# A change to a kernel

A Trainium2 kernel in raw Bass. Each change is traced through the code before it is run; then its result is given, and at the end why.

## The inputs

From the reference program:

~~~python
D_MODEL = 1024
BATCH = 1
SEQ = 256
DEPTH = 2
DEC_BATCH = 8
DEC_SEQ = 4
PAST_LEN = 256
PAGE_SIZE = 128
HEAD_DIM = 64
N_HEADS_A = D_MODEL // HEAD_DIM
MOBA_BLOCK = 256
MOBA_TOPK = 3
MOBA_QCHUNK = 128
DIL_GROUPS = ((128, 1), (512, 4), (2048, 16))
N_GROUPS_B = len(DIL_GROUPS)
N_HEADS_B = D_MODEL // (2 * HEAD_DIM)
W_MAX = max(w for w, _ in DIL_GROUPS)
ROT_DIM = HEAD_DIM // 4
ROPE_THETA = 500000.0
ATTN_SCALE = HEAD_DIM ** -0.5
D_FF = 2816
N_EXPERTS = 8
TOP_K = 2
D_FF_EXPERT = 3584
MOE_BLOCK = 128
N_A_LAYERS = DEPTH // 2
N_B_LAYERS = DEPTH - N_A_LAYERS
N_DENSE = (DEPTH + 1) // 2
N_MOE = DEPTH // 2
RMS_EPS = 1e-6
kernel_name = 'yoco_moba_dilated_moe_step'
~~~

The reference program's inputs, by name, type and shape:

~~~text
x_prompt: float32 [1, 256, 1024]
x_sample: float32 [8, 4, 1024]
cache_a_k: float32 [1, 20, 128, 16, 64]
cache_a_v: float32 [1, 20, 128, 16, 64]
cache_b_k: float32 [8, 256, 8, 64]
cache_b_v: float32 [8, 256, 8, 64]
page_table: int32 [8, 2]
norm_attn_a: float32 [1, 1024]
w_qkv_a: float32 [1, 1024, 3072]
qnorm_a: float32 [1, 64]
knorm_a: float32 [1, 64]
w_o_a: float32 [1, 1024, 1024]
norm_kv_b: float32 [1024]
w_kv_b: float32 [1024, 1024]
knorm_b: float32 [64]
norm_attn_b: float32 [1, 1024]
w_q_b: float32 [1, 1024, 1536]
qnorm_b: float32 [1, 64]
w_o_b: float32 [1, 512, 1024]
norm_ffn: float32 [2, 1024]
w_gu_dense: float32 [1, 1024, 5632]
w_down_dense: float32 [1, 2816, 1024]
w_router: float32 [1, 1024, 8]
w_gu_moe: float32 [1, 8, 1024, 7168]
w_down_moe: float32 [1, 8, 3584, 1024]
~~~

## The kernel

This version passes the check below. Parts that the changes do not touch are left out, as marked.

~~~python
import concourse.bass as bass
from concourse import mybir
from contextlib import ExitStack
F32 = mybir.dt.float32
F32R = mybir.dt.float32r
I32 = mybir.dt.int32
ALU = mybir.AluOpType
ACT = mybir.ActivationFunctionType
AXX = mybir.AxisListType.X
AXXY = mybir.AxisListType.XY
P = 128
D = 1024
KD = D // P
SEQ = 256
NSEQ, QLEN = 8, 4
NSAMP = NSEQ * QLEN
# ... lines 17 to 20 left out
DH = 64
# ... lines 22 to 24 left out
NE = 8
# ... lines 26 to 30 left out
TB = [(0, P), (P, P), (2 * P, NSAMP)]
# ... lines 32 to 37 left out
CAP, NG = 96, 3
HALF_W = (512, 384)
# ... lines 40 to 48 left out
for _name, _n in (("ident", P), ("headsum", 32), ("headspread", P), ("featsum", P), ("cos", T), ("sin", T), ("before", P),
                  ("ones", P), ("slots", P), ("expert", NE * 3), ("over", 2 * NE * 2), ("row0", 3 * NE), ("extra", NE), ("fold", NE),
# ... lines 51 to 69 left out
def build_program(nc, io):
    ctx = ExitStack()
    with ctx:
# ... lines 73 to 75 left out
        def sem(name):
            if name not in named:
                named[name] = ctx.enter_context(nc.semaphore(name))
            return named[name]
# ... lines 80 to 85 left out
        xT = sb("xT", [P, KD, T])
# ... lines 87 to 94 left out
        def con(name, rows=P):
            a, b = CONST[name]
            return cst[0:rows, a:b]
# ... lines 98 to 112 left out
        def attention(tag, nh, ng, nmask, off):
# ... lines 114 to 123 left out
            b["vraw"] = [in_raw(o, 1024, 2) if r else at(f"vraw{i}_{tag}", o, [P, 2, 512])[:, :, :] for i, (r, o) in enumerate(off["vraw"])]
            b["keys"] = [(in_raw(o, 4 * T, 1)[:, 0] if r else at(f"keys{i}_{tag}", o, [P, 4 * T])[:, :]).rearrange("p (b c n) -> p b c n", b=9, c=4)
                         for i, (r, o) in enumerate(off["keys"])]
# ... lines 127 to 163 left out
        def score_unit(b, k, g):
            t = next(i for i, js in enumerate(b["of"]) if k in js)
            first, n = b["of"][t][0], len(b["of"][t])
            return b["ng"] * first + n * g + k - first
# ... lines 168 to 177 left out
        def masked_place(b, unit):
            return next(i + 1 for i, (k, g) in enumerate(masked_order(b)) if score_unit(b, k, g) == unit)
        def masked_count(b, k):
            return max(i + 1 for i, (kk, _) in enumerate(masked_order(b)) if kk == k)
# ... lines 182 to 201 left out
        xtok = at("xtok", 0, [P, 3, D])
        act = at("act", 36864, [P, NG, 32 * KE])
        pm4 = at("pm4", 47616, [P, 3, NG, P])
        pmt4 = at("pmt4", 52224, [P, NG, T])
        sg = at("sg", 58368, [P, NG, 512])
        xg = at("xg", 64512, [P, NG, 32 * KD])
        out_rows = at("out_rows", 70656, [P, NG, 256])
        htok = at("htok", 12288, [P, 3, D])
        mixed = [at("mixed0", 12288, [P, 3, D]), at("mixed1", 24576, [P, 3, D])]
        zeros = at("zeros", 92928, [P, NG, 256])
        am = at("am", 78848, [P, NG, 512])
        pm = at("pm", 86016, [P, 3, P])
        xgs = at("xgs", 89088, [P, D])
        out_toks = at("out_toks", 73728, [P, D])
        rw = sb("rw", [P, KD, NE])
# ... lines 217 to 224 stand in the diff
        rowf = at("rowf", 93184, [P, 4, 3])
        rowi = at("rowi", 93312, [P, 4, 3], I32)
        mst = at("mst", 95264, [P, 3, 8])
        ovf = at("ovf", 95360, [P, 12, 2 * NE])
        tabf = at("tabf", 96128, [P, 16])
        tab = at("tab", 96192, [P, 16], I32)
        h_rows = nc.dram_tensor("h_rows", (NBLK + 1, CAP, D), F32, kind="Internal").ap()
        o_rows = nc.dram_tensor("o_rows", (NBLK + 1, CAP, D), F32, kind="Internal").ap()
        h_flat, o_flat = (x.rearrange("b s d -> (b s) d") for x in (h_rows, o_rows))
# ... lines 234 to 241 left out
        psum = ctx.enter_context(nc.psum_tensor("psum", [P, 8, 512], F32))
        ps = [psum[:, i, :] for i in range(8)]
# ... lines 244 to 267 left out
        def split_hi(eng, p, size):
# ... lines 269 to 271 left out
            nc.scalar.activation(whi[:, p % SPL, 0:size], raw[:, p % RAW, 0:size], ACT.Copy).then_inc(hi_ready, 1)
# ... lines 273 to 322 left out
        def key_load(eng, b, n, pages=None):
# ... lines 324 to 329 left out
            elif b["keys_after"][slot] is not None:
                eng.wait_ge(pieces_split, last_piece(b, b["keys_after"][slot]) + 1)
            if b is A:
# ... lines 333 to 360 left out
        def _(eng):
            eng.dma_start(cst[:, G0:NCONST], io["const"][:, G0:NCONST]).then_inc(sem("gains_loaded"), 16)
            eng.dma_start(xT[:, 0:KD // 2, :], io["xT"][:, 0:KD // 2, :]).then_inc(sem("x_loaded"), 16)
            eng.dma_start(xT[:, KD // 2:KD, :], io["xT"][:, KD // 2:KD, :]).then_inc(sem("x_rest"), 16)
# ... lines 365 to 414 left out
            def expert_loads(n, e, e_next, h_next, last=False):
                for q in range(RING, PER if last else PER + RING):
                    eng.wait_ge(pieces_used, PER * n + PRE + q - RING + 1)
                    expert_load(n, q, e if q < PER else e_next)
                    if q == RING + 2:
                        eng.wait_ge(sem("out_copied"), n + 1)
                        eng.dma_start(block_rows(o_rows, n), out_toks[0:CAP, :])\
                            .then_inc(sem("last_stored" if last else "out_stored"), 16)
                    if q == 20 and not last:
                        eng.wait_ge(sem("rows_moved"), 96)
                        eng.wait_ge(sem("xg_ready"), n + 1)
# ... lines 426 to 430 left out
            eng.wait_ge(sem("route_ready"), 3)
            over = entry(slice(T_N, T_N + 1), OVER)
            expert_loads(NE - 2, NE - 2, entry(slice(T_E, T_E + 1), NE - 1), entry(slice(T_H, T_H + 1), NBLK - 1))
            with eng.If(over == 0):
                expert_loads(NE - 1, NE - 1, None, None, last=True)
            with eng.Else():
# ... lines 437 to 441 left out
                expert_loads(OVER + NE - 1, NE - 1, None, None, last=True)
            for i in range(6):
                c, half = i // 2, i % 2
                t0, w = TB[c]
# ... lines 446 to 450 left out
        def _(eng):
            eng.dma_start(pgt[0:1, :], io["page_table"]).then_inc(sem("pages_loaded"), 16)
            eng.wait_ge(sem("x_loaded"), 16)
            for k in range(POOL_SQ):
                if k == KD // 2:
                    eng.wait_ge(sem("x_rest"), 16)
                nc.gpsimd.tensor_tensor(sq[:, k], xT[:, k], xT[:, k], ALU.mult).then_inc(sem("x_squared"), 1)
            eng.wait_ge(sem("pages_loaded"), 16)
            def cosine(b, r):
                eng.wait_ge(sem(f"gained_{b['tag']}"), r + 1)
                nc.gpsimd.tensor_tensor(b["dest"][r], b["gained"][r % 4], con("cos"), ALU.mult).then_inc(sem(f"waved_{b['tag']}"), 1)
            def sine(b, r):
                eng.wait_ge(sem(f"shuffled_{b['tag']}"), r + 1)
                nc.gpsimd.tensor_tensor(sq[:, 5 + r % 3], sq[:, 5 + r % 3], con("sin"), ALU.mult).then_inc(sem(f"waved_{b['tag']}"), 1)
# ... lines 465 to 512 left out
            def norm_add(tag, before):
                for k in range(1, KD):
                    if k == 1:
                        eng.wait_ge(sem("norm_squared"), norm_count(tag, 0) - POOL_SQ)
                    else:
                        eng.wait_ge(sem("norm_added"), before + k - 1)
# ... lines 519 to 586 left out
            eng.wait_ge(sem("rows_ready"), 6)
            eng.wait_ge(sem("route_ready"), 2)
            for c in range(3):
                w = TB[c][1]
                for i in range(2):
                    nc.gpsimd.indirect_dma_start(h_flat, bass.IndirectOffsetOnAxis(ap=rowi[0:w, i, c:c + 1], axis=0),
                                                 htok[0:w, c, :], None).then_inc(sem("rows_moved"), 16)
# ... lines 594 to 602 left out
        def _(eng):
# ... lines 604 to 617 left out
            def norm_total(tag, added):
                eng.wait_ge(sem("norm_added"), added)
                nc.tensor.matmul(ps[NORM_BANK[tag]][:, 0:T], con("featsum"), sq[:, 0], start=True, stop=True).then_inc(sem("norm_summed"), 1)
# ... lines 621 to 682 left out
            def turn_values(b, v):
# ... lines 684 to 689 left out
                for t0, n in TB:
                    ins = nc.tensor.transpose(ps[V_BANKS[v % 2]][0:n, t0:t0 + P], b["vT"][:, v, t0:t0 + n], con("ident"))
                ins.then_inc(sem(f"vtok_turned_{tg}"), 1)
            def attend(b):
# ... lines 694 to 696 left out
                def bank_free(k, g):
# ... lines 698 to 704 left out
                    elif ng == 1:
# ... lines 706 to 732 left out
                def turn_probs(k, kind):
# ... lines 734 to 750 left out
                    for c in range(2):
                        nc.tensor.transpose(bank[:, c * P:(c + 1) * P], p[:, c * P:(c + 1) * P], con("ident"))
                    w = P if kind == P_ else NSAMP
                    nc.tensor.transpose(bank[0:w, 2 * P:3 * P], p[:, 2 * P:2 * P + w], con("ident")).then_inc(sem(f"pt_turned_{tg}"), 1)
                def pair_values(ks, j):
# ... lines 756 to 762 left out
                    for c, t0, n in ((0, 0, 2 * P), (1, P, P)):
                        for i in range(2):
                            h = 2 * j + i
                            ins = nc.tensor.matmul(pv_out(b, j)[64 * i:64 * i + 64, t0:t0 + n], b["vtok"][:, c, h * DH:(h + 1) * DH],
# ... lines 767 to 769 left out
                def sample_values(k, z):
# ... lines 771 to 778 left out
                    for s in range(4):
                        n = 4 * z + s
                        slot = n % b["vring"]
                        for half in range(2):
                            for c in range(4):
                                at_ = 2 * P * s + P * half + 32 * c
                                ins = nc.tensor.matmul(out_bank[32 * c:32 * c + 32, 0:P], b["sblk"][:, at_:at_ + 32],
                                                       b["vraw"][slot][:, half, c * P:(c + 1) * P], start=False, stop=s == 3 and half == 1)
                        ins.then_inc(sem(f"spv_done_{tg}"), 1)
                pick = con("ident").rearrange("p (j s h q) -> p h s j q", j=4, s=4, h=2)
# ... lines 789 to 798 left out
                for t in range(n + lag + 2):
# ... lines 800 to 802 left out
                    elif kind == S_:
# ... lines 804 to 814 left out
                    elif kind2 == S_:
# ... lines 816 to 821 left out
            def router(part):
# ... lines 823 to 825 left out
                for c in range(4):
                    ins = nc.tensor.matmul(ps[6][32 * c:32 * c + 32, 0:T], rwg[:, 4 * part + c], xT[:, 4 * part + c], start=part == 0, stop=part == 1)
                if part == 1:
                    ins.then_inc(sem("routed"), 1)
            def residual(p0, tiles, tag, b, early=False):
                kn, xh, xl, tg = b["nj"], b["ohi"], b["olo"], b["tag"]
                per, groups = tiles[1], kn // 4
                first = 4 * (groups - 1)
                for m in range(2) if early else range(KD):
# ... lines 835 to 841 left out
                    for k in range(first) if early else range(first if m < 2 else 0, kn):
# ... lines 843 to 882 left out
            for m in range(KD):
                for part in range(2):
# ... lines 885 to 889 left out
                    elif part == 0:
# ... lines 891 to 900 left out
            residual(P_WOB, tiles_wob, "wob", B)
            def turn_rows(src, bank, i):
                half, c = i % 2, i // 2
                t0, w = TB[c]
                for u in range(4):
                    ins = nc.tensor.transpose(ps[bank][0:w, u * P:(u + 1) * P], src[:, 4 * half + u, t0:t0 + w], con("ident"))
                return ins
            def turn_gained(i):
# ... lines 909 to 922 stand in the diff
            ins.then_inc(sem("logits_turned"), 1)
            eng.wait_ge(sem("norm_added"), ROW_ADD + KD - 1)
# ... lines 925 to 944 stand in the diff
                for c, (t0, w) in enumerate(TB):
                    if c == 2:
                        eng.wait_ge(sem("y_added"), 2)
                    for r in range(NG):
                        for j in range(4):
                            row = slice(32 * j, 32 * j + 32)
                            ins = nc.tensor.matmul(ps[j + 4 * (c % 2)][0:w, 0:256], pmt4[row, r, t0:t0 + w],
                                                   out_rows[row, r, :], start=r == 0, stop=r == NG - 1)
                    ins.then_inc(sem("scattered"), 1)
            def one_hot_turn(r):
                if r == 0:
                    eng.wait_ge(sem("one_hot"), 2)
                if r == 2:
                    eng.wait_ge(sem("pmt_copied"), 1)
                for c, (t0, w) in enumerate(TB):
                    ins = nc.tensor.transpose(ps[(6, 7, 6)[r]][:, t0:t0 + w], pm4[0:w, c, r, :], con("ident", w)[:, 0:w])
                ins.then_inc(sem("one_hot_turned"), 1)
            def gather():
                eng.wait_ge(sem("one_hot"), 1)
                for c, (t0, w) in enumerate(TB):
# ... lines 965 to 994 stand in the diff
                        eng.wait_ge(sem("gated_up"), 6 * n + NG)
                    gate_or_up(n, q)
                    if last and q == 8:
                        eng.wait_ge(sem("out_copied"), n + 1)
                        one_hot_turn(0)
                        one_hot_turn(1)
                    if last and q == 11:
                        one_hot_turn(2)
                kk = 0
                for dq in range(EXP_DN):
                    q = EXP_GU + dq
                    take_expert(n, q)
                    if dq == 0:
                        eng.wait_ge(sem("act_ready"), 6 * n + NG)
                        eng.wait_ge(sem("out_copied"), n + 1)
                        if last:
                            eng.wait_ge(sem("pmt_copied"), NG)
                    for k in range(DN_CHUNKS[dq]):
                        if kk == 16:
                            eng.wait_ge(sem("act_ready"), 6 * n + 2 * NG)
                        for r in range(NG):
                            for j in range(4):
                                ins = nc.tensor.matmul(ps[6 + r // 2][32 * j:32 * j + 32, 256 * (r % 2):256 * (r % 2) + 256], act[:, r, 32 * kk:32 * kk + 32],
                                                       wexp[:, q % RING, k * D + 256 * j:k * D + 256 * j + 256],
                                                       start=kk == 0 and r != 1, stop=kk == KE - 1, skip_group_check=r < 2)
# ... lines 1020 to 1029 stand in the diff
            eng.wait_ge(sem("route_ready"), 3)
            over = eng.value_load(tab[0:1, T_N:T_N + 1], min_val=0, max_val=OVER)
            with eng.If(over == 0):
                expert(NE - 1, last=True)
                scatter()
            with eng.Else():
                with eng.Fori(0, OVER) as t:
                    expert(t + NE - 1)
                    expert_begin(t + NE)
                expert(OVER + NE - 1, last=True)
                scatter()
        @block.scalar
        def _(eng):
# ... lines 1043 to 1049 left out
            eps = con("eps")
            def square(k):
                nc.scalar.activation(sq[:, k], xT[:, k], ACT.Square).then_inc(sem("norm_squared"), 1)
# ... lines 1053 to 1055 left out
            def norm_hi(name, k, dst):
                nc.scalar.activation(dst[:, k], xT[:, k], ACT.Copy, scale=gain(name, k)).then_inc(sem("norm_hi_ready"), 1)
            def project(b, tiles, gains):
                nrot, nt, tg = b["nrot"], b["nrot"] + b["nv"], b["tag"]
                for m in range(nt):
                    if m % 2 == 0:
                        split_upto(b["pieces"] + m // 2 + 2)
                    if m < nrot:
# ... lines 1064 to 1070 left out
                        nc.scalar.activation(b["gained"][m % 4], ps[m % 4][:, 0:T], ACT.Copy, scale=gains(m))\
# ... lines 1072 to 1078 left out
            def copy_values(b, v):
# ... lines 1080 to 1084 left out
                nc.scalar.activation(b["vtok"][:, 0:2, v * P:(v + 1) * P], bank[:, 0:2 * P].rearrange("p (c n) -> p c n", c=2), ACT.Copy)
                nc.scalar.activation(b["vtok"][0:NSAMP, 2, v * P:(v + 1) * P], bank[0:NSAMP, 2 * P:3 * P], ACT.Copy)\
                    .then_inc(sem(f"vtok_done_{tg}"), 1)
            def attend(b):
                tg, nj, ng = b["tag"], b["nj"], b["ng"]
                def copy_probs(k, kind, u):
                    eng.wait_ge(sem(f"pt_turned_{tg}"), k + 1)
                    if kind == P_:
                        if u >= 4:
                            eng.wait_ge(sem(f"pv_done_{tg}"), u - 3)
                        nc.scalar.activation(b["pt"][:, u % 4, :], pt_bank(b, k)[:, 0:384], ACT.Copy).then_inc(sem(f"pt_copied_{tg}"), 1)
                        return
                    if u == 0:
                        eng.wait_ge(sem("sblk_cleared"), 1 if b is A else 2)
# ... lines 1099 to 1101 left out
                    nc.scalar.activation(b["spn"][0:NSAMP, :], pt_bank(b, k)[0:NSAMP, 2 * P:3 * P], ACT.Copy)
                    nc.scalar.activation(blk, pt_bank(b, k)[:, 0:2 * P].rearrange("p (k s x) -> p s k x", s=4, x=8), ACT.Copy)\
                        .then_inc(sem(f"pt_copied_{tg}"), 1)
                def exp(k, kind, u):
                    if k >= b["ps"] and ng == 1:
                        eng.wait_ge(sem(f"pt_turned_{tg}"), k - b["ps"] + 1)
# ... lines 1108 to 1110 left out
                    if kind == P_:
                        eng.wait_ge(sem(f"maxed_{tg}"), u + 1)
                        st = b["st"][:, u % 4]
                        for i, (lo, hi) in enumerate(((0, P), (P, 384))):
# ... lines 1115 to 1120 left out
                def normalise(k, u):
# ... lines 1122 to 1124 left out
                    nc.scalar.activation(p[:, 0:P], p[:, 0:P], ACT.Copy, scale=st[:, 16:17])
                    nc.scalar.activation(p[:, P:384], p[:, P:384], ACT.Copy, scale=st[:, 17:18]).then_inc(sem(f"probs_{tg}"), 1)
                def scale_out(z):
                    eng.wait_ge(sem(f"spv_done_{tg}"), 4 * (z + 1))
                    nc.scalar.activation(b["pvs"][:, :], ps[b["s_bank"]][:, 0:P], ACT.Copy, scale=b["sst"][:, z % 2, 8:9])                        .then_inc(sem("so_scaled"), 1)
                def sample_high(z):
                    eng.wait_ge(sem("picked"), b["z0"] + z + 1)
                    t0, j0 = SEQ + 16 * (z // (nj // 4)), 4 * z % nj
                    nc.scalar.activation(b["ohi"][:, j0:j0 + 4, t0:t0 + 16].rearrange("p j (s q) -> p j s q", q=QLEN),
                                         ps[b["s_bank"]][:, 0:64].rearrange("p (s j q) -> p j s q", s=4, j=4), ACT.Copy).then_inc(sem("so_high"), 1)
                def output_high(j):
                    eng.wait_ge(sem(f"pv_done_{tg}"), 2 * j + 2)
                    nc.scalar.activation(b["ohi"][:, j, 0:SEQ], pv_out(b, j), ACT.Copy).then_inc(sem(f"o_copied_{tg}"), 1)
# ... lines 1138 to 1141 left out
                def output(t):
# ... lines 1143 to 1145 left out
                    elif kind == S_:
# ... lines 1147 to 1151 left out
                for t in range(len(b["units"]) + 5):
                    now = jobs_of(b, t)
                    kind4, i4 = unit_at(b, t - 4)
                    if ng == 1:
                        if kind4 == S_:
                            sample_high(i4)
                        before = jobs_of(b, t - 1)
                        for k in before[0:1]:
# ... lines 1160 to 1166 left out
                        for k in before[1:2]:
                            copy_job(k)
                        output(t - 2)
                    else:
                        prompts = [k if k not in b["late"] else None for k in jobs_of(b, t - 1) if b["jobs"][k][0] == P_]
                        before = jobs_of(b, t - 2)
                        for k in prompts[0:1]:
                            if k is not None:
                                normalise(k, b["jobs"][k][1])
                        for k in before[0:1]:
# ... lines 1177 to 1182 left out
                        for k in before[1:2]:
                            copy_job(k)
                        for k in prompts[1:2]:
                            if k is not None:
# ... lines 1187 to 1202 left out
            for m in range(KD):
                if m % 2 == 0:
                    split_upto(P_WO + m // 2 + 2)
                elif m == 5:
# ... lines 1207 to 1212 left out
            for i in range(GU_P // 2 + 1):
# ... lines 1214 to 1220 left out
                if i >= 1:
                    for s in range(2):
                        t = 2 * (i - 1) + s
                        eng.wait_ge(sem("gated"), t + 1)
                        nc.scalar.activation(gh[:, t], gate_u[:, t % 4], ACT.Copy).then_inc(sem("act_hi"), 1)
# ... lines 1226 to 1237 left out
            for k in range(KD):
                eng.wait_ge(sem("added"), added("wob", k + 1))
                nc.scalar.activation(sq[:, k], xT[:, k], ACT.Square).then_inc(sem("norm_squared"), 1)
# ... lines 1241 to 1243 left out
            nc.scalar.activation(lg, ps[6][:, 0:T], ACT.Copy).then_inc(sem("logits_copied"), 1)
            eng.wait_ge(sem("mst_ready"), 1)
            eng.wait_ge(sem("rows_summed"), 1)
            nc.scalar.activation(mst[:, 0:2, 1], ps[5][:, 0:2], ACT.Sqrt, bias=eps, scale=1.0 / D)
            nc.scalar.activation(mst[0:NSAMP, 2, 1:2], ps[5][0:NSAMP, 2:3], ACT.Sqrt, bias=con("eps", NSAMP), scale=1.0 / D).then_inc(sem("column_ready"), 1)
            eng.wait_ge(sem("row_factor"), 1)
            eng.wait_ge(sem("v_stored"), 64)
            for i in range(6):
                half, c = i % 2, i // 2
                w = TB[c][1]
# ... lines 1254 to 1264 stand in the diff
                    .then_inc(sem(tag), 1)
            def expert(n, last=False):
                def silu(half, r):
                    wd = HALF_W[half]
                    eng.wait_ge(pieces_used, PER * n + PRE + 16 * half + 8)
                    if half == 1:
                        eng.wait_ge(sem("gated_up"), 6 * n + r + 1)
                    nc.scalar.activation(sg[:, r, 0:wd], ps[r][:, 0:wd], ACT.Silu).then_inc(sem("silu_done"), 1)
                nc.scalar.activation(qs[:, 0:1], eps, ACT.Silu)
                eng.wait_ge(pieces_used, PER * n + PRE)
                eng.wait_ge(sem("out_stored"), 16 * n + 16)
                for r in range(NG):
                    for j in range(4):
                        row = slice(32 * j, 32 * j + 32)
                        ins = nc.scalar.activation(out_toks[32 * r:32 * r + 32, 256 * j:256 * j + 256],
                                                   ps[6 + r // 2][row, 256 * (r % 2):256 * (r % 2) + 256], ACT.Copy)
                ins.then_inc(sem("out_copied"), 1)
                for r in range(NG):
                    silu(0, r)
                if last:
                    for r in range(NG):
                        eng.wait_ge(sem("one_hot_turned"), r + 1)
# ... lines 1287 to 1294 stand in the diff
                expert(n)
            eng.wait_ge(sem("route_ready"), 3)
            over = eng.value_load(tab[0:1, T_N:T_N + 1], min_val=0, max_val=OVER)
            def finish(last):
                expert(last, last=True)
                eng.wait_ge(pieces_used, PER * last + PER + PRE)
                eng.wait_ge(sem("last_stored"), 16)
                for i in range(2):
# ... lines 1303 to 1305 left out
            with eng.Else():
                with eng.Fori(0, OVER) as t:
                    expert(t + NE - 1)
                finish(OVER + NE - 1)
        @block.vector
        def _(eng):
# ... lines 1312 to 1320 left out
            def chain(ins):
                steps[0] += 1
                ins.then_inc(sem("vector_step"), 1)
                eng.wait_ge(sem("vector_step"), steps[0])
            V = nc.vector
            def norm_lo(tag, name, k, xh, xl):
                eng.wait_ge(sem("norm_hi_ready"), norm_count(tag, k))
                V.scalar_tensor_tensor(out=xl[:, k], in0=xT[:, k], scalar=gain(name, k), in1=xh[:, k].bitcast(F32), op0=ALU.mult, op1=ALU.subtract)\
                    .then_inc(sem("norm_lo_ready"), 1)
            def norm_factor(tag, dst):
                eng.wait_ge(sem("norm_root"), NORMS[tag] + 1)
                chain(V.reciprocal(dst[:, 0], rt[:, 0]))
            def head_floor(tag, dst):
                norm_factor(tag, dst)
                chain(V.scalar_tensor_tensor(out=rt[:, 0], in0=rt[:, 0], scalar=EPS, in1=rt[:, 0], op0=ALU.mult, op1=ALU.mult))
            def factors(b, g):
# ... lines 1337 to 1340 left out
                chain(V.reciprocal(rt[:, 1], rt[:, 1]))
                chain(V.tensor_copy(b["parts"][:, :], rt[:, 1]))
                V.scalar_tensor_tensor(out=b["parts"][:, :], in0=b["parts"][:, :].bitcast(F32), scalar=con("lowrow"), in1=rt[:, 1],
                                       op0=ALU.mult, op1=ALU.add).then_inc(sem(f"head_step_{tg}"), 1)
            def project(b, tiles):
                nrot, nt, tg = b["nrot"], b["nrot"] + b["nv"], b["tag"]
                for m in range(nt + 3):
# ... lines 1348 to 1364 left out
                    if m % 4 == 2 and 1 <= m // 4 <= (4 if b is A else 3):
# ... lines 1366 to 1373 left out
                    if m < nt and m % 2 == 0 and (b is A or m < nt - 2):
                        split_upto(b["pieces"] + m // 2 + 2)
                    if b is B and m == nt - 3:
                        factors(b, nrot // 4 - 1)
                        split_upto(b["pieces"] + nt // 2 + 1)
            def attend(b):
# ... lines 1380 to 1385 left out
                def masked_groups(k, u, gs):
                    st = b["st"][:, u % 4]
                    if ng > 1 and k >= b["ps"]:
                        eng.wait_ge(sem(f"pt_turned_{tg}"), k - b["ps"] + 1)
                    for g in gs:
                        eng.wait_ge(sem(f"scored_{tg}"), score_unit(b, k, g) + 1)
                        for i, (lo, hi) in enumerate(((0, P), (P, 384))):
# ... lines 1393 to 1401 left out
                def probabilities(k, u):
# ... lines 1403 to 1408 left out
                    chain(ins)
# ... lines 1410 to 1412 left out
                def late_probabilities(k, u):
                    st, p = b["st"][:, u % 4], b["p"][:, k % b["ps"]]
                    if k in b["vector_adds"]:
                        for g in range(1, ng):
                            chain(V.tensor_tensor(p[:, 0, :], p[:, 0, :], p[:, g, :], ALU.add))
# ... lines 1418 to 1433 left out
                            eng.wait_ge(sem(f"pt_turned_{tg}"), k - b["ps"] + 1)
# ... lines 1435 to 1446 left out
                def sample_low(z):
                    eng.wait_ge(sem("so_high"), b["z0"] + z + 1)
                    t0, j0 = SEQ + 16 * (z // groups), 4 * z % nj
                    high = b["ohi"][:, j0:j0 + 4, t0:t0 + 16].bitcast(F32).rearrange("p j (s q) -> p j s q", q=QLEN)
                    V.tensor_tensor(b["olo"][:, j0:j0 + 4, t0:t0 + 16].rearrange("p j (s q) -> p j s q", q=QLEN),
                                    ps[b["s_bank"]][:, 0:64].rearrange("p (s j q) -> p j s q", s=4, j=4), high, ALU.subtract)\
                        .then_inc(sem(f"so_copied_{tg}"), 1)
                def prompt_low(j):
                    eng.wait_ge(sem(f"o_copied_{tg}"), j + 1)
                    if j == 0:
                        eng.wait_ge(sem("k_stored"), 32 if b is A else 64)
# ... lines 1458 to 1462 left out
                def probs_job(k):
# ... lines 1464 to 1466 left out
                    else:
                        sample_probs(k, u)
                        if u + 1 < 2 * groups and b is A:
                            new_keys(eng, V.tensor_copy, b, u + 1)
                        if u == groups - 1 and b is A:
                            query_block(eng, V.tensor_copy, b, 1)
                if b is A:
# ... lines 1474 to 1476 left out
                for t in range(len(b["units"]) + 5):
                    now, before = jobs_of(b, t), jobs_of(b, t - 1)
                    low = unit_at(b, t - (3 if ng == 1 else 4))
                    kind4, i4 = unit_at(b, t - 4)
                    if ng == 1:
                        for k in before[1:2]:
# ... lines 1483 to 1491 left out
                    else:
# ... lines 1493 to 1498 left out
                        for k in before:
# ... lines 1500 to 1509 left out
                        for k in before:
                            if k in b["late"] and k not in b["vector_adds"]:
                                late_probabilities(k, b["jobs"][k][1])
                        if low[0] == P_ and not set(before) & set(b["vector_adds"]):
# ... lines 1514 to 1516 left out
                if b is A:
                    eng.wait_ge(sem("v_stored"), 32)
            def add_tile(m, tag):
                V.tensor_tensor(xT[:, m], xT[:, m], ps[m % 4][:, 0:T], ALU.add).then_inc(sem("added"), 1)
# ... lines 1521 to 1530 left out
            V.tensor_copy(spreads[:, :], con("headspread")).then_inc(sem("spreads_ready"), 1)
            project(A, tiles_a)
            attend(A)
            for m in range(KD):
# ... lines 1535 to 1541 left out
                elif m == 5:
# ... lines 1543 to 1582 left out
            chain(V.memset(rwg[:, :, :], 0.0))
            V.tensor_tensor(rwg[:, :, 0:NE], rw[:, :, :], cst[:, g1:g1 + KD].unsqueeze(2).to_broadcast([P, KD, NE]), ALU.mult).then_inc(sem("router_scaled"), 1)
# ... lines 1585 to 1587 left out
            V.memset(sel[:, :, :], 0.0)
            chain(V.memset(mst[:, :, :], 1.0))
            V.memset(mst[:, :, 0], 0.0).then_inc(sem("mst_ready"), 1)
            for m in range(KD):
                eng.wait_ge(tile_sem(tiles_wob, m), tile_count(tiles_wob, m))
                add_tile(m, "wob")
                V.tensor_scalar(hn[:, m], xT[:, m], cst[:, g1 + m:g1 + m + 1], None, ALU.mult).then_inc(sem("x_gained"), 1)
            def s3(i, rows=P):
                return sel[0:rows, i, :].rearrange("p (c e) -> p c e", e=NE)
            def bc(col):
                return mst[:, :, col:col + 1].to_broadcast([P, 3, NE])
            iota = con("expert").rearrange("p (c e) -> p c e", e=NE)
            def first_max(src, top, onehot):
                chain(V.tensor_reduce(mst[:, :, top], s3(src), AXX, ALU.max))
                chain(V.tensor_tensor(s3(2), s3(src), bc(top), ALU.is_ge))
                chain(V.scalar_tensor_tensor(out=s3(3), in0=s3(2), scalar=-64.0, in1=iota, op0=ALU.mult, op1=ALU.add))
                chain(V.tensor_reduce(mst[:, :, 7], s3(3), AXX, ALU.min))
                chain(V.tensor_tensor(s3(onehot), s3(3), bc(7), ALU.is_equal))
            eng.wait_ge(sem("logits_turned"), 1)
            V.tensor_copy(sel[:, 1, 0:16], ps[7][:, 0:16])
            chain(V.tensor_copy(sel[0:NSAMP, 1, 16:24], ps[7][0:NSAMP, 16:24]))
# ... lines 1609 to 1611 left out
            chain(V.scalar_tensor_tensor(out=s3(7), in0=s3(4), scalar=-3.0e38, in1=s3(1), op0=ALU.mult, op1=ALU.add))
            first_max(7, 6, 5)
            V.tensor_tensor(sel[:, 0, 0:16], sel[:, 4, 0:16], sel[:, 5, 0:16], ALU.add)
            V.tensor_tensor(sel[0:NSAMP, 0, 16:24], sel[0:NSAMP, 4, 16:24], sel[0:NSAMP, 5, 16:24], ALU.add).then_inc(sem("chosen"), 1)
# ... lines 1616 to 1618 left out
            for c, (t0, w) in enumerate(TB):
                ins = V.scalar_tensor_tensor(out=pslot[0:w, c, 0:NE], in0=ps[7][0:w, 32 + 8 * c:40 + 8 * c], scalar=1.0,
                                             in1=sel[0:w, 0, 8 * c:8 * c + 8], op0=ALU.add, op1=ALU.mult)
            chain(ins)
            def one_hot(e):
                for c, (t0, w) in enumerate(TB):
                    ins = V.tensor_scalar(pm[0:w, c, :], con("slots", w), pslot[0:w, c, e:e + 1], None, ALU.is_equal)
                ins.then_inc(sem("one_hot"), 1)
            def one_hot_last():
                for c, (t0, w) in enumerate(TB):
                    for r in range(NG):
                        ins = V.tensor_scalar(pm4[0:w, c, r, :].rearrange("p (j s) -> p j s", j=4),
                                              con("slots", w)[:, 32 * r:32 * r + 32].unsqueeze(1).to_broadcast([w, 4, 32]),
                                              pslot[0:w, c, NE - 1:NE], None, ALU.is_equal)
                ins.then_inc(sem("one_hot"), 1)
            def add_mixed(j, c):
                w = TB[c][1]
                ins = V.scalar_tensor_tensor(out=xtok[0:w, c, :], in0=mixed[j][0:w, c, :], scalar=mst[0:w, c, 6 + j:7 + j], in1=xtok[0:w, c, :],
                                             op0=ALU.mult, op1=ALU.add)
                if c == 2:
                    chain(ins)
            def add_rows(i):
                c, half = i // 2, i % 2
                w = TB[c][1]
                if i == 0:
                    eng.wait_ge(sem("route_ready"), 4)
                eng.wait_ge(sem("scattered"), c + 1)
                y = xtok[0:w, c, 512 * half:512 * half + 512].rearrange("p (j d) -> p j d", j=2)
                src = psum[0:w, 4 * (c % 2) + 2 * half:4 * (c % 2) + 2 * half + 2, 0:256]
                V.scalar_tensor_tensor(out=y, in0=src, scalar=gslot[0:w, c, NE - 1:NE], in1=y, op0=ALU.mult, op1=ALU.add)\
                    .then_inc(sem("y_added"), 1)
            one_hot(0)
            chain(V.tensor_tensor(mst[:, :, 3], mst[:, :, 6], mst[:, :, 5], ALU.subtract))
            V.tensor_tensor(mst[:, :, 3], mst[:, :, 3], mst[:, :, 2], ALU.mult).then_inc(sem("mst_ready"), 1)
            ov = lambda i: ovf[:, i, :]
            ovb = CONST["over"][0]
# ... lines 1655 to 1663 stand in the diff
            j0 = CONST["slots"][0]
            eng.wait_ge(sem("route_ready"), 1)
            chain(V.tensor_tensor_scan(ov(2), ov(1), ov(0), 0.0, ALU.mult, ALU.add))
            starts = ov(2).rearrange("p (e b) -> p e b", b=2)[:, :, 0]
            V.scalar_tensor_tensor(out=ovf[:, 3, 0:NE], in0=starts, scalar=float(CAP), in1=con("extra"), op0=ALU.mult, op1=ALU.add)
            V.tensor_tensor(s3(10), pslot[:, :, :], con("row0").rearrange("p (c e) -> p c e", e=NE), ALU.add)
            chain(V.tensor_scalar(s3(8), pslot[:, :, :], CAP + 0.5, None, ALU.is_gt))
            chain(V.tensor_tensor(s3(8), s3(8), ovf[:, 3, 0:NE].unsqueeze(1).to_broadcast([P, 3, NE]), ALU.mult))
            chain(V.tensor_tensor(s3(10), s3(10), s3(8), ALU.add))
            V.tensor_tensor(s3(8), s3(4), s3(10), ALU.mult)
            chain(V.tensor_tensor(s3(9), s3(5), s3(10), ALU.mult))
            V.tensor_reduce(rowf[:, 0, :], s3(8), AXX, ALU.add)
            chain(V.tensor_reduce(rowf[:, 1, :], s3(9), AXX, ALU.add))
            chain(V.tensor_scalar(rowf[:, 2:4, :], rowf[:, 0:2, :], float(CAP), None, ALU.add))
            V.tensor_copy(rowi.rearrange("p k c -> p (k c)"), rowf.rearrange("p k c -> p (k c)")).then_inc(sem("route_ready"), 1)
            chain(V.tensor_reduce(tabf[:, T_N:T_N + 1], ov(0), AXX, ALU.max))
            V.tensor_scalar(tabf[:, T_N:T_N + 1], tabf[:, T_N:T_N + 1], float(OVER), None, ALU.mult)
            chain(V.tensor_tensor(fours(0), four(ov(2)), cst[:, j0:j0 + OVER].unsqueeze(2).to_broadcast([P, OVER, 16]), ALU.is_equal))
            chain(V.tensor_tensor(fours(0), fours(0), four(ov(0)), ALU.mult))
            chain(V.tensor_reduce(ovf[:, 4, 0:OVER], fours(0), AXX, ALU.add))
            chain(V.tensor_tensor(fours(80), fours(0), four(ov_e), ALU.mult))
            chain(V.tensor_reduce(ovf[:, 5, 0:OVER], fours(80), AXX, ALU.add))
            V.tensor_scalar(tabf[:, T_E:T_E + OVER], ovf[:, 5, 0:OVER], NE - 1.0, None, ALU.add)
            V.memset(tabf[:, T_H + OVER:T_H + OVER + 1], NBLK - 1.0)
            chain(V.scalar_tensor_tensor(out=ovf[:, 6, 0:OVER], in0=cst[:, j0:j0 + OVER], scalar=-(OVER + 1.0), in1=ovf[:, 4, 0:OVER],
                                         op0=ALU.add, op1=ALU.mult))
            chain(V.tensor_scalar(tabf[:, T_H:T_H + OVER], ovf[:, 6, 0:OVER], NBLK - 1.0, None, ALU.add))
            V.tensor_copy(tab[:, :], tabf[:, :]).then_inc(sem("route_ready"), 1)
            eng.wait_ge(sem("column_ready"), 2)
            chain(V.tensor_scalar(mst[:, :, 5], mst[:, :, 4], 1.0, None, ALU.add))
            chain(V.reciprocal(mst[:, :, 6], mst[:, :, 5]))
            chain(V.tensor_tensor(mst[:, :, 7], mst[:, :, 6], mst[:, :, 4], ALU.mult))
# ... lines 1696 to 1702 stand in the diff
                    V.transpose(act[:, r, 32 * k0:32 * k0 + wd], am[:, r, 0:wd]).then_inc(sem("act_ready"), 1)
                def gate_up(half, r):
                    wd = HALF_W[half]
                    eng.wait_ge(sem("silu_done"), 6 * n + NG * half + r + 1)
                    eng.wait_ge(pieces_used, PER * n + PRE + 16 * half + 16)
                    if half == 1 or not first:
                        eng.wait_ge(sem("act_ready"), 6 * n + NG * half)
                    V.tensor_tensor(am[:, r, 0:wd], sg[:, r, 0:wd], ps[NG + r][:, 0:wd], ALU.mult).then_inc(sem("gated_up"), 1)
                if last:
                    one_hot_last()
# ... lines 1713 to 1719 stand in the diff
                    for r in range(NG):
# ... lines 1721 to 1726 stand in the diff
                    for r in range(NG):
                        for j in range(4):
# ... lines 1729 to 1735 stand in the diff
            with eng.If(over == 0):
                expert(NE - 1, last=True)
                for i in range(6):
                    add_rows(i)
            with eng.Else():
                steps[0] = before_last
                with eng.Fori(0, OVER) as t:
                    expert(t + NE - 1)
                expert(OVER + NE - 1, last=True)
                for i in range(6):
                    add_rows(i)
def constants():
# ... lines 1748 to 1759 left out
    half = DH // 8
    cos, sin = np.ones((P, T), np.float32), np.zeros((P, T), np.float32)
    inv = (500000.0 ** (-2.0 * np.arange(half, dtype=np.float32) / (2 * half))).astype(np.float32)
    pos = np.concatenate([np.arange(SEQ), np.tile(PAST + np.arange(QLEN), NSEQ)]).astype(np.float32)
    ang = (pos[None, :] * inv[:, None]).astype(np.float32)
    for h in range(0, P, DH):
        for o, sign in ((0, -1.0), (half, 1.0)):
            cos[h + o:h + o + half] = np.cos(ang)
            sin[h + o:h + o + half] = sign * np.sin(ang)
    put("cos", cos)
    put("sin", sin)
    put("before", i[:, None] < i[None, :])
    put("ones", 1.0)
    put("slots", (i[None, :] + 1.0) * np.ones((P, 1)))
    put("fold", i[:, None] % 32 == np.arange(NE)[None, :])
    put("expert", np.tile(np.arange(NE), 3)[None, :] * np.ones((P, 1)))
    over = np.concatenate([np.repeat(np.arange(NE), 2) - (NE - 1.0), np.tile([1.0 * CAP, 2.0 * CAP], NE)])
    put("over", over[None, :] * np.ones((P, 1)))
    block = np.where(np.arange(NE) < NE - 1, np.arange(NE), NBLK - 1)
    put("row0", np.tile(1.0 * CAP * block - 1.0, 3)[None, :] * np.ones((P, 1)))
    put("extra", (1.0 * CAP * (NE - 3 - block))[None, :] * np.ones((P, 1)))
    put("eps", EPS)
    return c
def masks():
# ... lines 1784 to 1800 left out
    for g, (win, dil) in enumerate(((128, 1), (512, 4), (2048, 16))):
# ... lines 1802 to 1806 left out
    return tuple(np.where(m, 0.0, NEG).astype(np.float32) for m in (ma, mb))
# ... lines 1808 to 1818 left out
def kernel(x_prompt, x_sample, cache_a_k, cache_a_v, cache_b_k, cache_b_v, page_table,
# ... lines 1820 to 1836 left out
    arrays = dict(
        xT=np.ascontiguousarray(x.reshape(T, KD, P).transpose(2, 1, 0)), const=const, mask_a=mask_a, mask_b=mask_b,
# ... lines 1839 to 1856 left out
~~~

## The check

Each version is built for the chip and then run in the instruction-level simulator with its race detector on. The run must end, and the outputs must be finite and agree with the reference within bounds. A version can fail by a data race, a semaphore race, a deadlock, NaN or inf, wrong values, a read of memory that it has not written, or a refusal by the build. The simulator fills memory that was never written with NaN and refuses most reads of bytes that still belong to an earlier tile.

## Change 1, to the kernel above

~~~diff
--- before.py
+++ after.py
@@ -217,8 +217,8 @@
         rwg = at("rwg", 96256, [P, KD, 32])
         ovw = at("ovw", 96256, [P, 256])
         lg = rt[:, 1, :]
-        FIRST_BANKS = (5, 0)
-        HN_BANK, X_BANK = (0, 1, 2, 3, 4, 6), (1, 2, 3, 4, 6, 7)
+        FIRST_BANKS = (0, 1, 5)
+        HN_BANK = (0, 1, 2, 3, 4, 6)
         sel = at("sel", 93696, [P, 12, 3 * NE])
         pslot = at("pslot", 94848, [P, 3, NE])
         gslot = at("gslot", 94944, [P, 3, NE])
@@ -909,14 +909,8 @@
                 if i == 0:
                     eng.wait_ge(sem("x_gained"), KD)
                 turn_rows(hn, HN_BANK[i], i).then_inc(sem("gained_turned"), 1)
-            def turn_raw(i):
-                eng.wait_ge(sem("rows_ready"), (2, 3, 4, 5, 6, 6)[i])
-                if i == 5:
-                    eng.wait_ge(sem("route_ready"), 1)
-                turn_rows(xT, X_BANK[i], i).then_inc(sem("x_turned"), 1)
             router(1)
             turn_gained(0)
-            turn_gained(1)
             eng.wait_ge(sem("logits_copied"), 1)
             for c, (t0, w) in enumerate(TB):
                 ins = nc.tensor.matmul(ps[7][0:w, 8 * c:8 * c + 8], lg[:, t0:t0 + w], con("fold"), start=True, stop=True)
@@ -925,20 +919,15 @@
             for c, (t0, w) in enumerate(TB):
                 ins = nc.tensor.matmul(ps[5][0:w, c:c + 1], sq[:, 0, t0:t0 + w], con("ones")[:, 0:1], start=True, stop=True)
             ins.then_inc(sem("rows_summed"), 1)
-            for i in range(2, 6):
+            for i in range(1, 6):
                 turn_gained(i)
             eng.wait_ge(sem("chosen"), 1)
-            for c, (t0, w) in enumerate(TB):
-                for d in range(c + 1):
-                    wd = TB[d][1]
-                    tri = con("before" if d == c else "ones", wd)[:, 0:w]
-                    ins = nc.tensor.matmul(ps[7][0:w, 32 + 8 * c:40 + 8 * c], tri, sel[0:wd, 0, 8 * d:8 * d + 8], start=d == 0, stop=d == c)
+            nc.tensor.matmul(ps[7][:, 32:56], con("before"), sel[:, 0, 0:24], start=True, stop=False, skip_group_check=True)
             for d in range(3):
-                wd = TB[d][1]
-                ins = nc.tensor.matmul(ps[7][:, 56:64], con("ones", wd), sel[0:wd, 0, 8 * d:8 * d + 8], start=d == 0, stop=d == 2)
+                n = 3 - d
+                ins = nc.tensor.matmul(ps[7][:, 40 + 8 * d:64].rearrange("p (c e) -> p c e", e=NE), con("ones"),
+                                       sel[:, 0, 8 * d:8 * d + 8].unsqueeze(1).to_broadcast([P, n, NE]), start=False, stop=d == 2, skip_group_check=True)
             ins.then_inc(sem("placed"), 1)
-            turn_raw(0)
-            turn_raw(1)
             def scatter():
                 eng.wait_ge(sem("pmt_copied"), NG)
                 eng.wait_ge(sem("last_copied"), 2)
@@ -965,30 +954,33 @@
                     eng.wait_ge(sem("rows_ready"), 2 * c + 2)
                     for r in range(NG):
                         for j in range(4):
-                            ins = nc.tensor.matmul(ps[FIRST_BANKS[r // 2]][32 * j:32 * j + 32, 256 * (r % 2):256 * (r % 2) + 256],
-                                                   pm[0:w, c, 32 * r:32 * r + 32], htok[0:w, c, 256 * j:256 * j + 256],
-                                                   start=c == 0 and r != 1, stop=c == 2, skip_group_check=r < 2)
-                ins.then_inc(sem("rows_gathered"), 1)
+                            ins = nc.tensor.matmul(ps[FIRST_BANKS[r]][32 * j:32 * j + 32, 0:256],
+                                                   pm[0:w, c, 32 * r:32 * r + 32], htok[0:w, c, 256 * j:256 * j + 256], start=c == 0, stop=c == 2)
+                        if c == 2:
+                            ins.then_inc(sem("rows_gathered"), 1)
             def take_expert(n, q):
                 before = PRE // RAW if q % RING < RAW else 0
                 eng.wait_ge(exp_loaded[q % RING], 16 * (PER // RING) * n + 16 * (before + q // RING + 1))
-            def gate_or_up(n, q):
+            def gate_or_up(n, q, first=False):
                 half, part, k = q // 16, q // 8 % 2, q % 8
                 wd = HALF_W[half]
                 take_expert(n, q)
                 for r in range(NG):
+                    if q == 0 and first and r < NG - 1:
+                        eng.wait_ge(sem("first_rows"), r + 1)
+                    elif q == 0 and first:
+                        eng.wait_ge(sem("xg_ready"), 1)
                     for j in range(4):
                         ins = nc.tensor.matmul(ps[NG * part + r][32 * j:32 * j + 32, 0:wd], xg[:, r, 32 * k:32 * k + 32],
                                                wexp[:, q % RING, wd * j:wd * j + wd], start=k == 0, stop=k == KD - 1)
                 ins.then_inc(pieces_used, 1)
-            def expert_begin(n):
-                eng.wait_ge(sem("xg_ready"), n + 1)
+            def expert_begin(n, first=False):
+                if not first:
+                    eng.wait_ge(sem("xg_ready"), n + 1)
                 for q in range(8):
-                    gate_or_up(n, q)
+                    gate_or_up(n, q, first)
             def expert(n, last=False):
                 for q in range(8, EXP_GU):
-                    if q == 8:
-                        eng.wait_ge(sem("x_rows"), 6)
                     if q == 16:
                         eng.wait_ge(sem("silu_done"), 6 * n + NG)
                     if q == 24:
@@ -1020,10 +1012,7 @@
                         kk += 1
                     ins.then_inc(pieces_used, 1)
             gather()
-            for i in range(2, 6):
-                turn_raw(i)
-            eng.wait_ge(sem("x_rows"), 2)
-            expert_begin(0)
+            expert_begin(0, first=True)
             for n in range(NE - 1):
                 expert(n)
                 expert_begin(n + 1)
@@ -1254,11 +1243,6 @@
                 eng.wait_ge(sem("gained_turned"), i + 1)
                 nc.scalar.activation(htok[0:w, c, 512 * half:512 * half + 512], ps[HN_BANK[i]][0:w, :], ACT.Copy, scale=mst[0:w, c, 2:3])\
                     .then_inc(sem("rows_ready"), 1)
-            def copy_raw(i):
-                half, c = i % 2, i // 2
-                w = TB[c][1]
-                eng.wait_ge(sem("x_turned"), i + 1)
-                nc.scalar.activation(xtok[0:w, c, 512 * half:512 * half + 512], ps[X_BANK[i]][0:w, :], ACT.Copy).then_inc(sem("x_rows"), 1)
             def out_copy(i, tag):
                 r0, nr = 2 * i, 2 - i
                 nc.scalar.activation(out_rows[:, r0:r0 + nr, :].rearrange("p r d -> p (r d)"), ps[6 + i][:, 0:256 * nr], ACT.Copy)\
@@ -1287,8 +1271,7 @@
                         nc.scalar.activation(pmt4[:, r, :], ps[(6, 7, 6)[r]][:, 0:T], ACT.Copy).then_inc(sem("pmt_copied"), 1)
                 for r in range(NG):
                     silu(1, r)
-            for i in range(6):
-                copy_raw(i)
+            eng.wait_ge(sem("route_ready"), 1)
             eng.wait_ge(sem("mst_ready"), 2)
             nc.scalar.activation(mst[:, :, 4], mst[:, :, 3], ACT.Exp).then_inc(sem("column_ready"), 1)
             for n in range(NE - 1):
@@ -1655,9 +1638,9 @@
             ov_e, ov_b = cst[:, ovb:ovb + 16], cst[:, ovb + 16:ovb + 32]
             cnt = ps[7][:, 56:64].unsqueeze(2).to_broadcast([P, NE, 2])
             V.tensor_tensor(ov(0).rearrange("p (e b) -> p e b", b=2), cnt, ov_b.rearrange("p (e b) -> p e b", b=2), ALU.is_gt).then_inc(sem("route_ready"), 1)
-            eng.wait_ge(sem("rows_gathered"), 1)
-            V.transpose(xg[:, 0:2, :].rearrange("p r n -> p (r n)"), ps[FIRST_BANKS[0]][:, 0:512])
-            V.transpose(xg[:, 2, :], ps[FIRST_BANKS[1]][:, 0:256]).then_inc(sem("xg_ready"), 1)
+            for r in range(NG):
+                eng.wait_ge(sem("rows_gathered"), r + 1)
+                V.transpose(xg[:, r, :], ps[FIRST_BANKS[r]][:, 0:256]).then_inc(sem("first_rows") if r < NG - 1 else sem("xg_ready"), 1)
             def fours(lo):
                 return ovw[:, lo:lo + 16 * OVER].rearrange("p (j x) -> p j x", j=OVER)
             four = lambda a: a.unsqueeze(1).to_broadcast([P, OVER, 16])
@@ -1696,7 +1679,14 @@
             V.tensor_tensor(s3(2), s3(4), bc(6), ALU.mult)
             chain(V.tensor_tensor(s3(3), s3(5), bc(7), ALU.mult))
             V.tensor_tensor(gslot[:, :, :], s3(2), s3(3), ALU.add).then_inc(sem("route_ready"), 1)
-            def expert(n, first=False, last=False):
+            def turn_tokens(c):
+                t0, w = TB[c]
+                for u in range(w // 32):
+                    for q in range(4):
+                        ins = V.transpose(xtok[32 * u:32 * u + 32, c, :].rearrange("t (k q f) -> t k q f", q=4, f=32)[:, :, q],
+                                          xT[32 * q:32 * q + 32, :, t0 + 32 * u:t0 + 32 * u + 32])
+                chain(ins)
+            def expert(n, first=False, last=False, tokens=None):
                 def turn(half, r):
                     wd, k0 = HALF_W[half], 16 * half
                     eng.wait_ge(sem("gated_up"), 6 * n + NG * half + r + 1)
@@ -1713,7 +1703,6 @@
                 for half in range(2):
                     if half == 1 and last:
                         eng.wait_ge(sem("rows_moved"), 192)
-                        eng.wait_ge(sem("x_rows"), 6)
                         eng.wait_ge(sem("route_ready"), 4)
                         for i in range(6):
                             add_mixed(i // 3, i % 3)
@@ -1721,6 +1710,8 @@
                         gate_up(half, r)
                     for r in range(NG):
                         turn(half, r)
+                    if half == 0 and tokens is not None:
+                        turn_tokens(tokens)
                 if not last:
                     eng.wait_ge(pieces_used, PER * n + PRE + EXP_GU)
                     eng.wait_ge(sem("xg_loaded"), 16 * n + 16)
@@ -1729,7 +1720,7 @@
                             ins = V.transpose(xg[32 * j:32 * j + 32, r, :], xgs[32 * r:32 * r + 32, 256 * j:256 * j + 256])
                     ins.then_inc(sem("xg_ready"), 1)
             for n in range(NE - 1):
-                expert(n, first=n == 0)
+                expert(n, first=n == 0, tokens=n - 1 if 1 <= n <= 3 else None)
             eng.wait_ge(sem("route_ready"), 3)
             over = eng.value_load(tab[0:1, T_N:T_N + 1], min_val=0, max_val=OVER)
             before_last = steps[0]
~~~

### Trace

1. The hunks in order:
- FIRST_BANKS becomes (0, 1, 5), HN_BANK is kept, and X_BANK goes.
- PE: `turn_raw` goes, and `turn_gained(1)` moves behind the logits and row-sum matmuls.
- PE: the slot counts become one `before` matmul over ps[7] columns 32:56 plus three broadcast `ones` matmuls up to column 64. The `turn_raw(0/1)` calls go.
- PE `gather`: one bank per r, with `rows_gathered` raised three times.
- PE `gate_or_up`/`expert_begin`: new `first` flag, waits on `first_rows` and `xg_ready`, and no `x_rows` at q == 8 or before `expert_begin(0)`.
- Scalar: `copy_raw` goes; a wait `route_ready` 1 is added.
- Vector: xg is turned per r, raising `first_rows` twice and `xg_ready` once.
- Vector: `turn_tokens(c)` fills xtok from xT in experts 1, 2 and 3; the `x_rows` 6 wait goes.

2. Moved `turn_gained(1)`. Could the chain lock up? Scalar needs `logits_copied` (its own), `mst_ready` 1, `rows_summed` and `row_factor` before its first row copy. None needs bank 1. PE reaches `rows_summed` after `turn_gained(0)`, then turns 1 to 5, and scalar takes `gained_turned` i+1 in order. Bank 6, used by i = 5, held router output, and `logits_copied` 1 stands before it. No cycle forms.

3. Slot counts. The first matmul gives, in column 32+8c+e, the count of earlier tokens inside block c. d = 0, n = 3 adds block 0's sum to 40:64 (c = 1, c = 2, total). d = 1 adds block 1's to 48:64, and d = 2 adds block 2's to 56:64. The old code computed the same: block c gets the blocks before it, and the total gets all three.

4. Written bits there. `start=True` clears bank 7's bits on all four quadrants and sets 32:56. At d = 0, columns 40:56 add, while 56:64 have clear bits and are overwritten; d = 1 and d = 2 add. The clear also hits logits columns 0:24, but vector has copied those before `chosen`, and nothing accumulates on them. `stop` is set only on 56:64. The Trainium skill says last_mm has no observable effect, and `skip_group_check=True` stands on all four matmuls.

5. Full 128-row operands: does `sel[:, 0, 16:24]` hold rubbish in rows 32 to 127? `V.memset(sel[:, :, :], 0.0)` covers them, the writer of index 0 touches only `sel[0:NSAMP, 0, 16:24]`, and the printed s3 writes use other indices. Those rows add zero. The memset precedes `chosen` on vector's FIFO, with `vector_step` waits between. Shapes: output [128, 3, 8] against moving [128, 3, 8] with a zero step, later n = 2 and 1. These are legal reads.

6. `gather`. c = 0 waits `rows_ready` 2, so banks 0 and 1 are copied out. Bank 5: scalar's Sqrt reads precede `row_factor`, hence `rows_ready`. Each (r, j) is its own bank and quadrant, so `start=c == 0` clears no neighbour. At c = 2, `rows_gathered` rises after each r. Vector reads bank 0 while PE writes bank 1, then bank 1 beside bank 5: separate banks.

7. First gate pass. q = 0, r = 0 writes bank 0 and reads xg[:, 0]; `first_rows` 1 follows vector's read of bank 0 and write of xg[:, 0]. r = 1 waits for 2, r = 2 for `xg_ready` 1. Bank 2 held `turn_gained(2)`, whose copy is covered by `rows_ready` 6 in gather's c = 2 trip. Part 1 (q = 8 to 15) uses banks 3, 4 and 5: 3 and 4 by the same wait, 5 by `xg_ready`. `xg_ready` still reaches n+1 for block n, so sync's wait and the later `expert_begin(n)` keep their counts.

8. Removed waits: what did `x_rows` and `x_turned` also guard? Scalar's `expert(0)` reads ps[6] and ps[7] into out_toks. `gained_turned` 6 orders bank 6. Bank 7 was ordered by `x_turned` 6; now `eng.wait_ge(sem("route_ready"), 1)` follows vector's reads of ps[7] for pslot and counts, and therefore `placed`. Down-projection writes to banks 6 and 7 wait `out_copied` 1 and `act_ready` 3. That is closed for PE and vector alike.

9. Might that dummy read now find unwritten PSUM, since raw turn 5 wrote bank 7 rows 0:32? Rows 32:128, columns 64:256, were read before without such a write, so earlier stages filled those. Bank 7's earlier tenants for rows 0:32 are in left-out lines; bank 6 rows 0:32 are filled by `turn_gained(5)`. Nothing printed shows a hole.

10. Scalar can now write out_toks (bytes 73728 to 77824) before gather ends. Gather reads pm at 86016 and htok at 12288 to 24576; the hn reads ended with `gained_turned` 6. No overlap is visible.

11. `turn_tokens`. c = 0: u = 0..3, q = 0..3; input [32, 8, 32] at partitions 32q, tokens t0+32u; output [32, 8, 32] at columns 128k+32q+f. A blockwise 32 by 32 turn gives xtok[t, 128k+32q+f] = xT[32q+f, k, t], the layout `turn_rows` produced. c = 2: w = 32, one u, tokens 256 to 287 of T = 288. One SBUF input, fp32, starts at 0/32/64/96. The operands are two-level in the free dimension where earlier transposes were flat; four-dimensional access patterns permit this, though the Trainium skill does not say more of this instruction.

12. Are xtok's bytes 0 to 12288 free? The old write came earlier, after scalar's `v_stored` 64. Vector inherits that through `rows_ready` to `rows_gathered`. Printed later tiles start at 12288. xT is its own `sb`, written last by `add_tile`, with many waited `vector_step` values before expert 1.

13. Step counts: n = 1, 2, 3 give c = 0, 1, 2, all before `before_last = steps[0]`, and no tokens inside Fori. `chain(ins)` closes each batch, so `add_mixed` sees finished xtok rows; it reads only 0:w.

14. Remaining order: scalar's new wait needs vector's count comparison, which needs `placed`, which needs `chosen`. Vector's `column_ready` 2 wait comes after `route_ready` 3. There is no loop. No printed line still waits on `x_rows` or `x_turned`.

15. Weighing: every bank handover has a wait, and the counts and layout agree. The riskiest new access is scalar's early read of bank 7, closed by the `route_ready` 1 wait. What remains is acceptance of the strided transpose and the unstopped columns. The forecast is a pass.

Verdict before the run: it passes the check (chance of passing: 82 in 100).

### Result

The version passed the check. It also gave the right result on a Trainium2 chip.

## Why change 1 passed

A near version failed with a data race:

~~~text
PsumBankConflict: PSUM bank conflict (core 0): Activation READ(psum) and the earlier DVE READ(psum) both use PSUM bank 7, partitions 0-31, and nothing orders them: the earlier instruction is DVE instruction #716 and engine Activation is only synchronized with DVE instructions through #715.
Prior Instruction I-17332 : DVE TensorTensor out=[dt.float32@ovf_134_set:[[192, 128], [1, 16]]] in=[dt.float32@psum_set+3640:[[4096, 128], [1, 8], [0, 2]], dt.float32@cst_set+1416:[[1518, 128], [1, 16]]] op=AluOpType.is_gt  update:S[route_ready]++1
[cut]
~~~

From that version to this one:

~~~diff
--- before.py
+++ after.py
@@ -1272,4 +1272,5 @@
                 for r in range(NG):
                     silu(1, r)
+            eng.wait_ge(sem("route_ready"), 1)
             eng.wait_ge(sem("mst_ready"), 2)
             nc.scalar.activation(mst[:, :, 4], mst[:, :, 3], ACT.Exp).then_inc(sem("column_ready"), 1)
~~~

The riskiest place is PSUM bank 7 between ScalarE and VectorE. Scalar's `expert(0)` copies `ps[6 + r // 2]` into `out_toks`, and r = 2 reads bank 7. VectorE reads the counts from `ps[7][:, 56:64]` in the `is_gt` instruction that raises `route_ready` to 1.

Before the change, `turn_raw(5)` waited on `route_ready` 1 and `copy_raw(5)` waited on `x_turned` 6, so scalar came after that read. Both are removed. `mst_ready` 2 does not replace them: it is raised by the printed instruction just before `is_gt`, likely the #715 of the message.

The near version lacks only `eng.wait_ge(sem("route_ready"), 1)`. Its message names DVE #716 at psum+3640 = 7 * 512 + 56, the count read, against an Activation read on partitions 0-31. The Activation instruction is cut; likely it is the r = 2, j = 0 copy. With the line added, scalar waits for the `is_gt` itself, and VectorE's earlier pslot reads finish behind `chain(ins)`.

The deciding rule is in the message and the Trainium skill's PSUM page: two engines may not use one bank and quadrant at once, reads against reads included. The page reports ScalarE-read with VectorE-read raising the collision on 20 of 20 executes. The near version on a chip: not run.

The trace in hindsight. The forecast was right. Step 8 decided it: it asked what `x_rows` and `x_turned` had guarded, found bank 7, and closed it with the `route_ready` 1 wait, the one line the near version lacks. Step 9 rested on left-out lines for the earlier writers of bank 7, and step 12 partly on left-out tiles. The result settles the doubts of step 15: the build accepts the strided `V.transpose` and the matmul group whose columns 32:56 never see a stop, and the values come out right in the simulator and on the chip. It also settles step 9 for the simulator: no unwritten PSUM was read.

To carry over. When a change deletes a copy stage, list the waits that the stage carried for other engines, and check that each remaining reader of the same PSUM bank is still ordered after the other engine's last read, since two reads of one bank and quadrant also collide.
